# A change to a kernel

A Trainium2 kernel in raw Bass. Each change is traced through the code before it is run; then its result is given, and at the end why.

## The inputs

From the reference program:

~~~python
D_MODEL = 1024
BATCH = 1
SEQ = 256
DEPTH = 1
HEAD_DIM = 64
SB_HEADS = 8
MB_HEADS = 8
SB_WIDTH = SB_HEADS * HEAD_DIM
MB_WIDTH = MB_HEADS * HEAD_DIM
SB_QBLOCK = 128
MB_BLOCK = 256
MB_TOPK = 3
MB_QCHUNK = 64
REL_BUCKETS = 32
REL_MAX_DIST = 128
IN_WIDTH = 3 * SB_WIDTH + 3 * MB_WIDTH + 2 * D_MODEL
N_EXPERTS = 64
N_GROUPS = 8
TOPK_GROUPS = 4
TOPK_EXPERTS = 8
EXPERT_FF = 256
SHARED_FF = 256
ROUTED_SCALE = 2.5
MOE_ROW_BLOCK = 256
N_MOD = 6
EPS = 1e-6
NEG = -1e30
D_CONV = D_MODEL
CONV_WIDTH = 3
MLA_HEADS = 8
QK_NOPE = 128
QK_ROPE = 64
V_HEAD = 128
Q_LORA = 256
KV_LORA = 128
ROPE_THETA = 10000.0
Q_BLOCK = 128
MEM_LEN = 256
MEM_HEADS = 4
MEM_HEAD_DIM = D_MODEL // MEM_HEADS
N_EXPERTS_2 = 16
EXPERT_FF_2 = 1024
CAPACITY_FACTOR = 2
IN_COLS = 3 * D_CONV + Q_LORA + KV_LORA + QK_ROPE + 2 * D_MODEL
_drawn_inputs = setup_inputs
def setup_inputs(seed=0):
    out = dict(first_inputs(seed))
    for name, value in second_inputs(seed + 1).items():
        if name != "x":
            out[name + "_2"] = value
    return out
def setup_inputs(seed=0):
    import zlib
    import numpy as np
    out = dict(_drawn_inputs(seed))
    spreads = {}
    factors = {'norm_mix_g_2': 2.917,
     'conv_b_2': 4.249,
     'q_norm_g_2': 8.0,
     'kv_norm_g_2': 8.0,
     'b_gate_2': 8.0,
     'norm_mem_g_2': 8.0,
     'norm_memkv_g_2': 8.0,
     'norm_moe_g_2': 10.209,
     'norm_final_g_2': 8.031}
    for name, (base, spread) in spreads.items():
        noise = np.random.default_rng([zlib.crc32(name.encode()), seed]).standard_normal(out[name].shape)
        drawn = base * np.exp(spread * noise) if base else spread * noise
        out[name] = __import__('jax').numpy.asarray(drawn.astype(out[name].dtype))
    for name, factor in factors.items():
        out[name] = (out[name] * factor).astype(out[name].dtype)
    return out
~~~

## The kernel

This version passes the check below. Parts that the changes do not touch are left out, as marked.

~~~python
import math
from contextlib import ExitStack
import numpy as np
import concourse.bass as bass
from concourse import mybir
F32 = mybir.dt.float32
F32R = mybir.dt.float32r
I32 = mybir.dt.int32
ALU = mybir.AluOpType
ACT = mybir.ActivationFunctionType
AX = mybir.AxisListType.X
P = 128
D = 1024
KT = D // P
T = 256
# ... lines 16 to 18 left out
HEADS = 8
PAIRS = HEADS // 2
HD = 64
E1, FF1 = 64, 256
# ... lines 23 to 30 left out
STEADY = 18 + 12 * ROUNDS1
PIECES = 8
PIECE_AT = {_p: _u for _u, _p in enumerate((10, 11, 13, 14, 16, 17, 19, 20))}
UP_SH_AT, DOWN_SH_AT = 8, 22
FIRST_SLOT = [3 * _p for _p in range(6)] + [18 + 12 * _i + _m for _i in range(ROUNDS1) for _m in (0, 3, 6)]
GATES = [2] * 6 + [2, 2, 4] * ROUNDS1
REUSED = {FIRST_SLOT[_p] + GATES[_p] + 6: _u // 2 + 1 for _p, _u in PIECE_AT.items() if _u % 2}
# ... lines 38 to 43 left out
MEMH = 4
RING, SLOT = 6, 4096
# ... lines 46 to 51 stand in the diff
    VEC[_name] = (sum(n for _, n in VEC.values()), _rows)
VEC2 = {}
# ... lines 54 to 61 stand in the diff
def shape_tables():
    r = np.arange(P)
    cst = np.zeros((P, C_WIDTH), np.float32)
    cst[:, C_ID:C_ID + P] = np.eye(P)
# ... lines 66 to 72 stand in the diff
    cst[:, C_PIDX] = r
    cst[r, C_SUM1 + r % E1] = 1.0
    cst[r[r % 32 < E2], C_SUM2 + r[r % 32 < E2] % 32] = 1.0
    half = MLA_ROPE // 2
    inv = (1.0 / (10000.0 ** (np.arange(0, MLA_ROPE, 2, dtype=np.float32) / np.float32(MLA_ROPE)))).astype(np.float32)
    ang = np.arange(T, dtype=np.float32)[None, :] * inv[:, None]
    rope = np.zeros((P, R_WIDTH), np.float32)
# ... lines 80 to 98 left out
    order = np.zeros((P, S_WIDTH), np.float32)
# ... lines 100 to 105 left out
    onehot = (np.arange(32)[:, None] == bucket[None, :]).astype(np.float32)
    return {"cst": cst, "rope": rope, "buckets": onehot, "order": order}
ADA_FIRST, ADA = 4, 12
ADA_BEHIND = {2: (4,), 3: (5, 6), 4: (7, 8), 5: (9,)}
ADA_ORDER = (0, 2, 1, 3) + tuple(range(ADA_FIRST, ADA))
IN_A = {}
CHUNKS_A = [("w_ada", 512 * ADA_ORDER[_j], 512, 8) for _j in range(ADA_FIRST)]
for _c in range(10):
    IN_A[_c] = len(CHUNKS_A)
# ... lines 115 to 118 left out
CHUNKS_B = [("w_in_2", 3072, 512, 8), ("w_in_2", 0, 512, 8), ("w_in_2", 512, 512, 8), ("w_uq_2", 0, 1536, 2), ("w_ukv_2", 0, 2048, 1)]
# ... lines 120 to 129 left out
SLOT_A, NA = slots_of(CHUNKS_A, 0)
SLOT_B, NAB = slots_of(CHUNKS_B, NA)
NB = NAB - NA
NU = NA - 1
# ... lines 134 to 175 left out
def build(nc, a, out):
    ctx = ExitStack()
    with ctx:
        def sb(name, shape, dt=F32):
            return ctx.enter_context(nc.sbuf_tensor(name, shape, dt))
        def sem(name):
            return ctx.enter_context(nc.semaphore(name))
# ... lines 183 to 185 left out
        ring = nc.alloc_sbuf_tensor_at("ring", [P, RING, SLOT], F32, offset=ring_place)
        ring_r = nc.alloc_sbuf_tensor_at("ring_r", [P, RING, SLOT], F32R, offset=ring_place)
        NBUF, BUF = 13, KT * T
        sb("arena_place", [P, NBUF * BUF])
        place = nc.sbuf_base - NBUF * BUF * 4
# ... lines 191 to 204 stand in the diff
            return arena_r[:, i * BUF + off:i * BUF + off + n]
        def tiles(i, n=KT):
            return buf(i, n * T).rearrange("p (k t) -> p k t", t=T)
        ident = cst[:, C_ID:C_ID + P]
# ... lines 209 to 215 stand in the diff
        V1 = buf(4).rearrange("p (t f) -> p t f", t=TT)
        G1 = tiles(5, 16)
        merged = tiles(8)
# ... lines 219 to 225 stand in the diff
        ada_rows = [buf(6, 512, 1024), buf(6, 512, 1536)]
        late_rows = [buf(9, 512, 0), buf(9, 512, 512)]
# ... lines 228 to 233 stand in the diff
        mx1 = small[:, 0:4].rearrange("p (i t) -> p i t", i=2)
# ... lines 235 to 248 left out
        wr1 = buf(10, KT * E1).rearrange("p (k e) -> p k e", k=KT)
# ... lines 250 to 254 left out
        Pg1 = buf_r(5, TT * XW, 0).rearrange("p (t c) -> p t c", t=TT)
# ... lines 256 to 268 stand in the diff
        y_s = buf(4, D, 0)
# ... lines 270 to 279 left out
        rope = buf(10, R_WIDTH)
# ... lines 281 to 288 left out
        wr2 = wr2_flat[:, 0:KT * E2].rearrange("p (k e) -> p k e", k=KT)
        gu2_s = rt[:, 1184:1696]
        yn = tiles(4)
# ... lines 292 to 300 left out
        PARTS = {"h1": (tiles_r(0), tiles_r(1)), "O": (tiles_r(2), tiles_r(7)),
                 "merged": (tiles_r(9), tiles_r(8)), "h4": (tiles_r(2), tiles_r(1)), "conv": (tiles_r(2), tiles_r(5)),
                 "mla": (tiles_r(1), tiles_r(6)), "yn": (tiles_r(2), tiles_r(4)), "h5": (tiles_r(3), tiles_r(1)),
                 "mo": (tiles_r(3), tiles_r(2))}
# ... lines 305 to 314 stand in the diff
        mem_normed, mem_moved = sem("memory_normed"), sem("memory_moved")
        kv_in, kv_made, kv_copied = sem("memory_weights_arrived"), sem("memory_piece_made"), sem("memory_piece_copied")
# ... lines 317 to 327 stand in the diff
        bank_free = [sem(f"bank{i}_free") for i in range(BANKS + 1)]
# ... lines 329 to 332 left out
        bias_staged = sem("bias_staged")
        sb_abs, sb_soft, sb_rest, sb_arg, sb_exp, sb_a = (
            sem(n) for n in ("sb_abs_ready", "sb_softplus_ready", "sb_log_rest_ready", "sb_log_a_ready", "sb_exp_ready", "sb_a_ready"))
        at_max, at_exp, at_p_ready = sem("softmax_max_ready"), sem("softmax_exp_ready"), sem("softmax_p_ready")
# ... lines 337 to 340 left out
        x_high, x_low = sem("activation_high_ready"), sem("activation_low_ready")
        again_in = sem("x_arrived_again")
# ... lines 343 to 348 left out
        up_sh_in, up_made, up_copied = (sem(n) for n in ("shared_up_loaded", "shared_up_made", "shared_up_used"))
        y20_done = sem("first_rows_done_moe2")
        y0_done, pT_done, pT_copied, scattered = (sem(n) for n in ("y0_done", "onehot_transposed", "onehot_copied", "scattered"))
        acc_read = sem("accumulators_read")
        down_sh_in = sem("shared_down_arrived")
# ... lines 354 to 364 left out
        block = ctx.enter_context(nc.Block())
        def bank(name):
            return psum[:, AT[name][0], :]
        def full(eng, name):
            eng.wait_ge(bank_full[AT[name][0]], AT[name][1] + 1)
            return bank(name)
        def evacuated(eng, name):
            eng.wait_ge(bank_free[AT[name][0]], AT[name][1] + 1)
        def frees(ins, name):
            ins.then_inc(bank_free[AT[name][0]], 1)
        def where(chunk_id):
            part, n = chunk_id
            chunks, at, base, loads = (CHUNKS_A, SLOT_A, 0, load_a) if part == "a" else (CHUNKS_B, SLOT_B, NA, load_b)
            s = at[n] % RING
            return s, loads[s], 16 * sum(pieces(chunks[m]) for m in range(n + 1) if at[m] % RING == s)
        def pieces(spec):
            return 2 if spec[:3] == ("w_in_2", 3072, 512) else 1
        added = [buf(11, SLOT), buf(9, SLOT)]
        ORDER2 = (0, 1, "first added", "second added", 2, 3, 4, 5)
# ... lines 384 to 396 stand in the diff
                return added[1], load_x[1], 0
            s = (NA + NB + j) % RING
            return ring[:, s, :], load_b[s], sum(pieces(CHUNKS_B[m]) for m in range(len(CHUNKS_B)) if SLOT_B[m] % RING == s)
        def gate_and_up(c, first):
            if first and c == PARTED:
# ... lines 402 to 409 left out
        def _(sp):
            def load(ap, spec, done):
                name, c0, cols, k = spec
                if spec[:3] == ("w_in_2", 3072, 512):
                    dst = ap.rearrange("p (k c) -> p k c", k=k)
                    src = a[name][0].rearrange("(k p) c -> p k c", p=P)
                    sp.dma_start(dst[:, :, 0:448], src[:, :, 3072:3520]).then_inc(done, 16)
                    sp.dma_start(dst[:, :, 448:512], src[:, :, 3456:3520]).then_inc(done, 16)
                elif name == "shared_gate":
                    dst = ap[:, 0:KT * FF1].rearrange("p (k f) -> p k f", k=KT)
                    sp.dma_start(dst, a["w_gate_sh"][0].rearrange("(k p) f -> p k f", p=P)).then_inc(done, 16)
                elif spec == CHUNKS_A[IN_A[0]]:
                    dst = ap.rearrange("p (k c) -> p k c", k=k)
                    for h, landed in enumerate((first_in, done)):
                        sp.dma_start(dst[:, 4 * h:4 * h + 4, :], a[name][0, 512 * h:512 * h + 512, 0:cols].rearrange("(k p) c -> p k c", p=P))\
                          .then_inc(landed, 16)
# ... lines 426 to 439 stand in the diff
                for h in range(2) if c else halves:
# ... lines 441 to 451 stand in the diff
                    full(sp, "shg")
                else:
                    sp.wait_ge(used_a, i + ((NA if m < RING else NU) + m - RING + 1))
            def gate_or_up(m, w, e0, e1, i=0):
                reuse(m)
                c = m % RING
# ... lines 458 to 474 left out
            def quad(m, e, i=0):
                for g, w in enumerate(("w_gate_e", "w_up_e")):
# ... lines 477 to 479 left out
                down(m + 5, e[2], e[3], i)
            def experts(col, n):
                at = lambda j: slice(col + j, col + j + 1) if isinstance(col, int) else bass.ds(col + j, 1)
                return [sp.value_load(tab_i[0:1, at(j)], min_val=0, max_val=E1 - 1) for j in range(n)]
            full(sp, f"av{PAIRS - 1}")
            memory_weights(0, (0,))
            sp.dma_start(up_sh, a["w_up_sh"][0].rearrange("(k p) f -> p k f", p=P)).then_inc(up_sh_in, 16)
            pair(0, (E1 - 4, E1 - 3))
            pair(3, (E1 - 2, E1 - 1))
# ... lines 489 to 495 stand in the diff
                pair(21 + i * 12, es[2:4])
                quad(24 + i * 12, es[4:8])
            extra = sp.value_load(tab_i[0:1, PLANNED + EXTRA:PLANNED + EXTRA + 1], min_val=0, max_val=EXTRA // 4)
# ... lines 499 to 511 stand in the diff
                    dst = gate_and_up(c, first)
                    for g, w in enumerate(("w_exp_gate_2", "w_exp_up_2")):
                        src = a[w][0, i * 4 + (c // 4 + 4 * (not first))].rearrange("(p k) f -> p (k f)", p=P)
                        sp.dma_start(dst[g], src[:, (c % 4) * 2 * FF2:((c % 4) + 1) * 2 * FF2]).then_inc(landed, 16)
                else:
                    f0 = (c - 16) // 2 * 2 * P
                    rows = lambda j: a["w_exp_down_2"][0, i * 4 + (j + 4 * (not first)), f0:f0 + 2 * P, :]
                    if c < LAST_ROWS:
                        dst = place.rearrange("p (e k) -> p e k", e=2)
                        for j in range(2):
                            sp.dma_start(dst[:, j], rows(2 * (c % 2) + j).rearrange("(p k) f -> p (k f)", k=2)).then_inc(landed, 16)
                    else:
# ... lines 524 to 540 stand in the diff
                    sp.wait_ge(used_b, i * 24 + (NB + 24 + c - RING2 + 1))
                    expert2(c, i, False)
# ... lines 543 to 547 left out
        def arrived(eng, chunk_id):
            _, done, value = where(chunk_id)
            eng.wait_ge(done, value)
        def arrived_moe1(eng, m, i=None):
# ... lines 552 to 554 left out
            eng.wait_ge(load_a[s], count if i is None else i * (16 * DMAS[m]) + count)
        def arrived_moe2(eng, i, c, n=0):
            _, landed, base = slot2(c, not n)
            parts = [2] * LAST_ROWS + [4] * (24 - LAST_ROWS)
            same = lambda first, last: sum(parts[m] for m in range(last) if slot2(m, first)[1] is landed)
            if n:
# ... lines 561 to 587 stand in the diff
            def copy_out(name, dst, src=None):
                src = full(act, name) if src is None else src
                frees(A(dst, src, ACT.Copy), name)
            turns_a = [None]
            def high(k, quarters=range(4)):
                if k >= len(SPLIT):
                    return
                for q in quarters:
                    if k == 0 and q == 0:
                        act.wait_ge(first_in, 16)
                    if q == (2 if k == 0 else 0):
# ... lines 599 to 601 left out
                        if part == "a":
                            if m >= RING:
                                act.wait_ge(used_a, m - RING + 1)
                        elif m - NA < RING:
                            act.wait_ge(used_a, turns_a[0] * 6 + (STEADY + m - RING + 1 + NU - NA))
                        else:
                            act.wait_ge(used_b, m - NA - RING + 1)
                    whole, _, hi = split_views(k, q)
                    A(hi, whole, ACT.Copy).then_inc(w_high, 1)
            def x_high_part(name, half):
# ... lines 612 to 617 stand in the diff
            act.wait_ge(x_in, 16)
            for j in range(4):
# ... lines 620 to 626 stand in the diff
                act.wait_ge(act_step, count)
# ... lines 628 to 642 left out
            for c in range(6):
                high(1 + c)
                for j in range(2):
                    nm = f"in{c}_{j}"
                    if c in (0, 1, 3, 4):
                        m = 4 * (c - (c > 2)) + 2 * j
                        if m < 12:
                            act.wait_ge(bias_out, 16)
# ... lines 651 to 658 left out
            for p in range(PAIRS + 1):
# ... lines 660 to 669 left out
                if p < PAIRS:
                    act.wait_ge(sb_abs, 3 * p + 2)
# ... lines 672 to 677 stand in the diff
                          accum_out=sm1[:, i, 1:2]).then_inc(at_exp, 1)
                    nm = f"in{6 + p}_0"
                    copy_out(nm, G1[:, 4 * p:4 * p + 2, :], full(act, nm).rearrange("p (k t) -> p k t", t=T))
                if p == PAIRS:
# ... lines 682 to 685 left out
                if p < PAIRS:
                    high(7 + p, (0, 1))
                    if p:
                        full(act, f"av{p - 1}")
# ... lines 690 to 692 left out
                    nm = f"in{6 + p}_1"
# ... lines 694 to 699 stand in the diff
                act.wait_ge(merged_ready, 2 * half + 2)
# ... lines 701 to 725 left out
            def moe1_pass(p, m, gu, j, i3=0, i12=0, late=0):
                d = 2 if gu == 4 else 1
                act.wait_ge(used_a, i12 + (NU + m + gu))
# ... lines 729 to 733 left out
                if not late and p + i3 == UP_SH_AT:
                    act.wait_ge(up_made, 1)
                    act.wait_ge(mem_normed, 1)
                    A(memM, memN, ACT.Copy).then_inc(mem_moved, 1)
                u = None if late else PIECE_AT.get(p + i3)
                if u is not None:
                    act.wait_ge(kv_made, u + 1)
# ... lines 741 to 748 left out
                act.wait_ge(used_a, i12 + (NU + m + gu + d))
# ... lines 750 to 764 left out
            def squares_of_x(j, done, dst=sq[1]):
                A(dst[:, 2 * j:2 * j + 2, :], xT[:, 2 * j:2 * j + 2, :], ACT.Square).then_inc(done, 1)
            def high_pair(name, j):
                A(PARTS[name][0][:, 2 * j:2 * j + 2, :], hT[:, 2 * j:2 * j + 2, :], ACT.Copy).then_inc(x_high, 1)
            for j in range(4):
                act.wait_ge(acc_read, j + 1)
# ... lines 771 to 776 stand in the diff
                if j % 2 == 0:
                    high(kb + 1, (j, j + 1))
                squares_of_x(j, act_squares)
                for k in (2 * j, 2 * j + 1):
                    ins = A(sq_g[:, k, :], xT[:, k, :], ACT.Square, scale=vcol("final_g", k))
# ... lines 782 to 802 left out
            def latent_exp(s):
                act.wait_ge(at_max, HEADS + s + 1)
# ... lines 805 to 839 left out
            x_high_part("yn", 0)
            high(kb + 15)
            act.wait_ge(merged_ready, 8)
            x_high_part("yn", 1)
            high(kb + 16)
# ... lines 845 to 850 stand in the diff
                act.wait_ge(row_mean, n + 1)
# ... lines 852 to 858 left out
            def memory_exp(s):
                act.wait_ge(at_max, 2 * HEADS + s + 1)
# ... lines 861 to 885 left out
            act.wait_ge(at_max, 2 * HEADS + MEMH + 1)
# ... lines 887 to 895 left out
            act.sem_inc(y20_copied, 1)
            with act.Fori(0, TURNS2) as i:
                for e in range(4):
                    act.wait_ge(used_b, i * 24 + (NB + 4 * e + 4))
# ... lines 900 to 907 left out
            for j in range(4):
                act.wait_ge(acc_read, 5 + j)
                A(sq[1][:, 2 * j:2 * j + 2, :], xT[:, 2 * j:2 * j + 2, :], ACT.Square).then_inc(act_squares, 1)
# ... lines 911 to 919 left out
        def _(dve):
# ... lines 921 to 935 left out
            def x_low_part(name, half):
                hi, lo = PARTS[name]
                for q in (4 * half, 4 * half + 2):
                    k = slice(q, q + 2)
                    dve.wait_ge(x_high, 4 * PART_AT[name] + q // 2 + 1)
                    V.tensor_tensor(lo[:, k, :], WHOLE_X[name][:, k, :], hi[:, k, :].bitcast(F32), ALU.subtract).then_inc(x_low, 1)
            dve.wait_ge(vec_in, 16)
            dve.wait_ge(cst_in, 16)
            V.memset(bias_st[:, T:PAD], NEG).then_inc(bias_staged, 1)
# ... lines 945 to 954 left out
            def mean(n):
# ... lines 956 to 959 left out
                dve.sem_inc(mean_ready, 1)
# ... lines 961 to 970 left out
            def mean_of_parts(name, rstd):
# ... lines 972 to 974 left out
                dve.sem_inc(mean_ready, 1)
# ... lines 976 to 978 left out
            dve.wait_ge(x_in, 16)
# ... lines 980 to 996 left out
            for c in range(6):
# ... lines 998 to 1003 left out
                if c == 2:
                    dve.wait_ge(mem_in, 16)
# ... lines 1006 to 1014 left out
            for p in range(PAIRS + 1):
                h = 2 * p
                if p < PAIRS:
                    full(dve, f"zz{p}")
                    z = psum[:, 0:2, 0:W3]
                    dve.wait_ge(sb_abs, 3 * p + 1)
                    step(V.tensor_scalar(sc_lb, z, HD ** -0.5, 0.0, ALU.mult, ALU.min))
# ... lines 1022 to 1028 stand in the diff
                    frees(V.scalar_tensor_tensor(sc_p[:, :, P:W3], s[:, :, P:W3], HD ** -0.5, biasT[:, h:h + 2, :], ALU.mult, ALU.add),
                          f"ss{p}")
# ... lines 1031 to 1036 left out
                if p < PAIRS:
# ... lines 1038 to 1044 left out
                    dve.wait_ge(at_exp, 2 * p + 2)
# ... lines 1046 to 1052 left out
                if p:
                    ps = full(dve, f"av{p - 1}").rearrange("p (b t) -> p b t", b=2)
                    dve.wait_ge(x_high, 4 * PART_AT["O"] + p)
                    frees(V.tensor_tensor(o_lo[:, p - 1::4, :], ps, o_hi32[:, p - 1::4, :], ALU.subtract), f"av{p - 1}")
                if p < PAIRS:
# ... lines 1058 to 1063 left out
                    dve.sem_inc(sb_arg, 1)
# ... lines 1065 to 1067 left out
            dve.sem_inc(x_low, 4)
# ... lines 1069 to 1088 left out
            dve.wait_ge(again_in, 16)
# ... lines 1090 to 1125 left out
            dve.sem_inc(route_ready, 1)
            dve.wait_ge(act_func, 9)
            step(V.tensor_scalar(lg, lg, 1.0, None, ALU.add))
# ... lines 1129 to 1135 stand in the diff
            for g in range(TT * GROUPS):
# ... lines 1137 to 1184 left out
            dve.sem_inc(route_ready, 1)
# ... lines 1186 to 1228 left out
            dve.wait_ge(order_in, 16)
# ... lines 1230 to 1252 left out
            dve.sem_inc(route_ready, 1)
# ... lines 1254 to 1266 left out
            dve.sem_inc(route_ready, 1)
# ... lines 1268 to 1358 left out
            def add_accumulated(j, gate):
                if gate is None:
                    dve.wait_ge(scattered2, 4 * TURNS2 + j + 1)
                else:
                    dve.wait_ge(scattered, j + 1)
# ... lines 1364 to 1374 left out
            def low_pair(name, j):
                hi, lo = PARTS[name]
                k = slice(2 * j, 2 * j + 2)
                dve.wait_ge(x_high, 4 * PART_AT[name] + j + 1)
                V.tensor_tensor(lo[:, k, :], WHOLE_X[name][:, k, :], hi[:, k, :].bitcast(F32), ALU.subtract).then_inc(x_low, 1)
            def low_gained(j):
                hi, lo = PARTS["h4"]
                dve.wait_ge(x_high, 4 * PART_AT["h4"] + j + 1)
# ... lines 1383 to 1385 left out
                ins.then_inc(x_low, 1)
# ... lines 1387 to 1427 left out
            dve.sem_inc(q_scaled, 1)
# ... lines 1429 to 1436 left out
            dve.wait_ge(rope_in, 16)
# ... lines 1438 to 1520 left out
            for j in range(4):
# ... lines 1522 to 1526 left out
                V.tensor_tensor(yn[:, 2 * j:2 * j + 2, :], yn[:, 2 * j:2 * j + 2, :], g, ALU.add).then_inc(merged_ready, 1)
# ... lines 1528 to 1548 left out
            def row_mean_of(name, n):
# ... lines 1550 to 1552 left out
                dve.sem_inc(row_mean, 1)
# ... lines 1554 to 1567 left out
            for h in range(MEMH):
                ps = full(dve, f"mO{h}").rearrange("p (k t) -> p k t", t=T)
                dve.wait_ge(x_high, 4 * PART_AT["mo"] + h + 1)
# ... lines 1571 to 1573 left out
            dve.sem_inc(x_low, 4)
# ... lines 1575 to 1606 left out
            dve.sem_inc(route_ready, 1)
# ... lines 1608 to 1614 left out
            for ahead in (g2_copied, aT2_ready, y21_copied):
                dve.sem_inc(ahead, 1)
            with dve.Fori(0, TURNS2) as i:
# ... lines 1618 to 1642 left out
                dve.wait_ge(used_b, i * 24 + (NB + 24))
# ... lines 1644 to 1654 left out
            dve.sem_inc(row_mean, 1)
# ... lines 1656 to 1662 left out
        def _(pe):
# ... lines 1664 to 1674 left out
            def product(ps_of, w, x, arriving=None, gives=None):
# ... lines 1676 to 1678 left out
                for k in range(nk):
                    if (k0 + k) % 2 == 0:
                        pe.wait_ge(x_low, 4 * PART_AT[name] + (k0 + k) // 2 + 1)
# ... lines 1682 to 1728 left out
            def chunk(part, n, whole=True):
                name, _, cols, k = (CHUNKS_A if part == "a" else CHUNKS_B)[n]
# ... lines 1731 to 1737 left out
                return v(ring_r[:, (s + 1) % RING, :]), v(ring_r[:, s, :])
            chunk_a = lambda n, cols=None: chunk("a", n)
            chunk_b = lambda n, cols=None: chunk("b", n)
            def used(sem_, slots=2):
# ... lines 1742 to 1748 stand in the diff
            def columns(n, place=None, rows=None, gives=None):
                evacuated(pe, f"ada{n}")
# ... lines 1751 to 1757 left out
            def modulation(n, place, gives=None):
# ... lines 1759 to 1769 left out
                if ADA_FIRST < n < ADA - 2:
                    columns(n - 1, gives=(used_a, 1)).then_inc(mod_full, 1)
# ... lines 1772 to 1792 left out
            def project_by_halves(w):
                hi, lo = PARTS["h1"]
                for half in range(2):
                    for j in range(2):
                        name = f"in0_{j}"
                        ps = bank(name) if half else start(name)
                        for t in range(2):
                            c = slice((2 * j + t) * P, (2 * j + t + 1) * P)
                            for k in range(4 * half, 4 * half + 4):
                                if j == 0 and t == 0 and k % 2 == 0:
                                    pe.wait_ge(x_low, 4 * PART_AT["h1"] + k // 2 + 1)
# ... lines 1804 to 1852 left out
            for p in range(PAIRS):
                start(f"zz{p}")
                q, k = [QK[r, p, :] for r in halves], [QK[r, 4 + p, :] for r in halves]
                for i in range(2):
                    ins = mm(psum[:, i, 0:T], k[i][:, 0:P], q[i], start=True, stop=True)
                    if p and i == 0:
                        ins.then_inc(used_a, 2)
# ... lines 1860 to 1937 left out
            pe.wait_ge(wr1_in, 16)
# ... lines 1939 to 2035 left out
            def memory_piece(u):
# ... lines 2037 to 2049 left out
                ins.then_inc(kv_made, 1)
            def shared_down():
                pe.wait_ge(down_sh_in, 16)
# ... lines 2053 to 2055 left out
            def moe1_pass(p, m, j, kind, prev, i3=0, turn_i=None, copied=None, nxt=None, turned_next=None, late=0):
# ... lines 2057 to 2071 left out
                for g in range(2):
# ... lines 2073 to 2084 left out
                    ins.then_inc(used_a, gu // 2)
# ... lines 2086 to 2120 left out
                if not late and p + i3 == UP_SH_AT:
                    pe.wait_ge(up_sh_in, 16)
# ... lines 2123 to 2130 left out
                for half in range(2):
# ... lines 2132 to 2138 left out
                    if half:
                        ins.then_inc(used_a, d)
# ... lines 2141 to 2184 left out
            for j in range(4):
                scatter1(2, 2 * j, 2 * j + 2).then_inc(scattered, 1)
# ... lines 2187 to 2190 left out
            for q in range(4):
                pe.wait_ge(x_low, 4 * PART_AT["h4"] + q + 1)
# ... lines 2193 to 2243 left out
            for j in range(4):
                ps = start(f"kn{j}")
                for t in range(2):
                    c0 = (2 * j + t) * HK
                    ins = mm(ps[:, t * T:(t + 1) * T], w[:, 0, c0:c0 + MLA_NOPE], low[:, 2, :], start=True, stop=True)
                    if j == 0 and t == 0:
                        ins.then_inc(used_b, 1)
# ... lines 2251 to 2256 left out
            pe.wait_ge(rope_in, 16)
            perm = rope[:, R_PERM:R_PERM + P]
            for j in range(3):
# ... lines 2260 to 2262 left out
                for n, m in enumerate((4 + 2 * j, 5 + 2 * j) if j < 2 else (3,)):
                    ins = mm(ps[:, n * T:(n + 1) * T], perm, low[:, m, :], start=True, stop=True)
                    if j == 0 and n == 0:
                        ins.then_inc(used_b, 1)
# ... lines 2267 to 2287 left out
            def latent_turn(h, gives=None):
                pe.wait_ge(at_p_ready, HEADS + h + 1)
# ... lines 2290 to 2348 left out
            def memory_turn(h, gives=None):
                pe.wait_ge(at_p_ready, 2 * HEADS + h + 1)
# ... lines 2351 to 2385 left out
            for t in range(TT):
                if t:
                    ins.then_inc(used_b, 2)
# ... lines 2389 to 2418 left out
            pe.wait_ge(wr2_in, 16)
# ... lines 2420 to 2473 left out
            pe.sem_inc(pwT2_done, 1)
            pe.sem_inc(scattered2, 4)
            def moe2_turn(i, n):
# ... lines 2477 to 2481 left out
                for e in range(4):
# ... lines 2483 to 2487 left out
                    for c in range(4 * e, 4 * e + 4):
# ... lines 2489 to 2499 left out
                        ins.then_inc(used_b, 1)
# ... lines 2501 to 2518 left out
                for c in range(16, LAST_ROWS, 2):
# ... lines 2520 to 2523 left out
                    down_products(c - 15, lambda e: pair[e // 2][:, e % 2, 1]).then_inc(used_b, 2)
                for c in range(LAST_ROWS, 24):
                    arrived_moe2(pe, i, c, n)
                    w = slot2(c, not n)[0].rearrange("p (e f) -> p e f", e=4)
                    down_products(c - 16, lambda e: w[:, e]).then_inc(used_b, 1)
# ... lines 2529 to 2556 left out
                    done(ins, "row7")
# ... lines 2558 to 2565 stand in the diff
                vectors[0:32, off + r0:off + r0 + n] = rows.T
            else:
                vectors[:, off + r0:off + r0 + n] = rows.reshape(n, P).T
    columns = lambda v: v[0].T.reshape(KT, P, T).transpose(1, 0, 2).reshape(P, KT * T)
    return {**rest, "vectors": vectors, "x_columns": columns(rest.pop("x")), "mem_columns": columns(rest.pop("mem_2"))}
_OUTS = [((1, T, D), "float32")]
def kernel(**inputs):
    import numpy as _np
# ... lines 2574 to 2580 stand in the diff
        arrays[f"in_{name}_dram"] = x
        aps[name] = nc.dram_tensor(f"in_{name}_dram", x.shape, _mybir.dt.from_np(x.dtype), kind="ExternalInput").ap()
    out = nc.dram_tensor("out_0_dram", _OUTS[0][0], _mybir.dt.from_np(_np.dtype(_OUTS[0][1])), kind="ExternalOutput").ap()
# ... lines 2584 to 2586 left out
~~~

## The check

Each version is built for the chip and then run in the instruction-level simulator with its race detector on. The run must end, and the outputs must be finite and agree with the reference within bounds. A version can fail by a data race, a semaphore race, a deadlock, NaN or inf, wrong values, a read of memory that it has not written, or a refusal by the build. The simulator fills memory that was never written with NaN and refuses most reads of bytes that still belong to an earlier tile.

## Change 1, to the kernel above

~~~diff
--- before.py
+++ after.py
@@ -46,6 +46,7 @@
 RING2 = 8
 BANKS = 7
 PAD = 383
+ROWS_BIAS = 16
 VEC = {}
 for _name, _rows in (("c", 8), ("b_ada", 48), ("norm1_g", 8), ("norm2_g", 8), ("final_g", 8), ("norm_mix_g_2", 8),
                      ("norm_mem_g_2", 8), ("norm_memkv_g_2", 8), ("norm_moe_g_2", 8), ("norm_final_g_2", 8)):
@@ -54,8 +55,10 @@
 for _name, _rows in (("b_gate_2", 16), ("conv_w_2", 24), ("conv_b_2", 8), ("q_norm_g_2", 2), ("kv_norm_g_2", 1),
                      ("rel_bias", 8)):
     VEC2[_name] = (sum(n for _, n in VEC2.values()), _rows)
-C_ID, C_BEFORE, C_ONES, C_BEFORE2, C_AFTER, C_IOTA, C_SEL, C_PIDX, C_SUM1, C_SUM2 = 0, 128, 256, 384, 512, 640, 768, 769, 770, 834
-C_WIDTH = 850
+VEC2_AT = sum(n for _, n in VEC.values())
+VEC_WIDTH = VEC2_AT + sum(n for _, n in VEC2.values())
+C_ID, C_BEFORE, C_ONES, C_AFTER, C_IOTA, C_SEL, C_PIDX, C_SUM1, C_SUM2 = 0, 128, 256, 384, 512, 640, 641, 642, 706
+C_WIDTH = 722
 S_MUL, S_KEY, S_CAP, S_MULR, S_KEYR, S_RANK = 0, 1, 2, 3, 3 + E1, 3 + 2 * E1
 S_WIDTH = S_RANK + PLANNED
 R_COS, R_SIN, R_PERM, R_WIDTH = 0, 256, 512, 640
@@ -66,7 +69,6 @@
     before = (r[:, None] < r[None, :]).astype(np.float32)
     cst[:, C_BEFORE:C_BEFORE + P] = before
     cst[:, C_ONES:C_ONES + P] = 1.0
-    cst[:, C_BEFORE2:C_BEFORE2 + P] = before
     cst[:, C_AFTER:C_AFTER + P] = before.T
     cst[:, C_IOTA:C_IOTA + P] = r[None, :]
     cst[::32, C_SEL] = 1.0
@@ -191,14 +193,14 @@
         arena = nc.alloc_sbuf_tensor_at("arena", [P, NBUF * BUF], F32, offset=place)
         arena_r = nc.alloc_sbuf_tensor_at("arena_r", [P, NBUF * BUF], F32R, offset=place)
         cst = sb("constants", [P, C_WIDTH])
-        vec = sb("vectors", [P, 256])
+        vec = sb("vectors", [P, VEC_WIDTH])
         mod = sb("mod", [P, 48])
         items = sb("items", [P, 2, TT, ITEMS])
         small = sb("small", [P, 64])
-        rbias = sb("router_bias_rows", [P, E1])
+        added_place = sb("added_place", [P, SLOT])
         tab_i = sb("item_table", [1, ITEMS], I32)
         psum = ctx.enter_context(nc.psum_tensor("psum", [P, 8, 512], F32))
-        bias_table = nc.dram_tensor("bias_table", (HEADS, PAD), F32, kind="Internal").ap()
+        bias_table = nc.dram_tensor("bias_table", (HEADS, ROWS_BIAS, PAD), F32, kind="Internal").ap()
         def buf(i, n=BUF, off=0):
             return arena[:, i * BUF + off:i * BUF + off + n]
         def buf_r(i, n=BUF, off=0):
@@ -209,7 +211,6 @@
         before = cst[:, C_BEFORE:C_BEFORE + P]
         after = cst[:, C_AFTER:C_AFTER + P]
         ones = cst[:, C_ONES:C_ONES + P]
-        mask3 = cst[:, C_BEFORE:C_BEFORE + 3 * P]
         iota = cst[:, C_IOTA:C_IOTA + P]
         xT, hT = tiles(0), tiles(1)
         QK = tiles(2, 16)
@@ -219,7 +220,8 @@
         memK, memV = tiles(11), buf(12).rearrange("p (t f) -> p t f", t=TT)
         memN, memM = memK, tiles(1)
         sq, sq_g, sq_mem = [tiles(8), tiles(9)], tiles(7), tiles(12)
-        kv_w = [[buf(i).rearrange("p (k c) -> p k c", k=4) for i in (4, 7)] for c in range(PIECES // 2)]
+        kv_w = [[buf(i).rearrange("p (k c) -> p k c", k=4) for i in (4,)] + [added_place[:, 0:BUF].rearrange("p (k c) -> p k c", k=4)]
+                for c in range(PIECES // 2)]
         up_sh = buf(12).rearrange("p (k f) -> p k f", k=KT)
         csil = buf(6, 8, 256)
         cs32 = items.rearrange("p a t i -> p (a t i)")[:, 0:256].rearrange("p (k c) -> p k c", k=KT)
@@ -228,6 +230,8 @@
         onehot = buf(6, T, 768)
         bias_st = buf(2, PAD)[0:HEADS, :]
         biasT = buf(10).rearrange("p (h c) -> p h c", h=HEADS)
+        def bias_rows(p0):
+            return bass.AP(bias_table.tensor, P - 1 - p0, [[PAD - 1, ROWS_BIAS], [PAD * ROWS_BIAS, HEADS], [1, T]])
         W3 = 3 * P
         sc_L, sc_lb, sc_a, sc_p, sc_pT = (buf(8, 2 * W3, 2 * i * W3).rearrange("p (h c) -> p h c", h=2) for i in range(5))
         sc_lr = sc_L
@@ -256,13 +260,14 @@
         Pw1 = [buf(5, T, (3 + i) * T).rearrange("p (t c) -> p t c", t=TT) for i in range(3)]
         PT1 = [buf_r(9, T, (4 + i) * T) for i in range(3)]
         order = buf(10, S_WIDTH, 1536)
+        rbias = buf(10, E1, 1792)
         rT = buf(10, 512, 512)
         y_hi, y_lo = buf_r(6, D, 0), buf_r(6, D, D)
         y_hi32 = y_hi.bitcast(F32)
         sil1, aT1 = buf(10, 256, 1024), buf(10, 256, 1280)
         wslot = small[:, 48:51]
         xg = buf(3, KT * P).rearrange("p (k c) -> p k c", k=KT)
-        down_sh = buf(7).rearrange("p (k c) -> p k c", k=2)
+        down_sh = added_place[:, BUF:SLOT].rearrange("p (k c) -> p k c", k=2)
         shg_s, sha = (buf(10, 512, o).rearrange("p (k t) -> p k t", t=T) for o in (0, 512))
         rt = buf(7)
         gu_s = buf(5, 512, 1536)
@@ -305,10 +310,10 @@
         WHOLE_X = {"h1": hT, "merged": merged, "h4": hT, "conv": gbT, "mla": oT, "yn": yn, "h5": hT}
         PART_AT = {x: i for i, x in enumerate(PARTS)}
         def vcol(name, k):
-            table, off = (VEC, 0) if name in VEC else (VEC2, P)
+            table, off = (VEC, 0) if name in VEC else (VEC2, VEC2_AT)
             return vec[:, off + table[name][0] + k:off + table[name][0] + k + 1]
         def vcols(name):
-            table, off = (VEC, 0) if name in VEC else (VEC2, P)
+            table, off = (VEC, 0) if name in VEC else (VEC2, VEC2_AT)
             return vec[:, off + table[name][0]:off + table[name][0] + table[name][1]]
         vec_in, x_in, mem_in, cst_in = sem("vectors_arrived"), sem("x_arrived"), sem("mem_arrived"), sem("constants_arrived")
         tables_in, x_squared = sem("small_tables_arrived"), sem("x_squared")
@@ -317,11 +322,13 @@
         bias_out, bias_in = sem("bias_rows_written"), sem("bias_table_arrived")
         order_in = sem("order_constants_arrived")
         wr1_in, rope_in, wr2_in = sem("router1_arrived"), sem("rope_arrived"), sem("router2_arrived")
+        rbias_in = sem("router_bias_arrived")
         out_done = sem("output_written")
         load_a = [sem(f"ring_slot{i}_loaded_a") for i in range(RING)]
         load_b = [sem(f"ring_slot{i}_loaded_b") for i in range(RING)]
         load_x = [sem(f"added_slot{i}_loaded") for i in range(RING2 - RING)]
         first_in = sem("first_input_half_loaded")
+        load_ahead = sem("block_ahead_loaded")
         load_once, load_parted = sem("first_turn_slot_loaded"), sem("first_turn_parted_slot_loaded")
         used_a, used_b = sem("chunks_used_a"), sem("chunks_used_b")
         bank_full = [sem(f"bank{i}_full") for i in range(BANKS + 1)]
@@ -384,13 +391,16 @@
         once = buf(5, SLOT)
         parted = (buf(8), buf(1))
         LAST_ROWS = 22
-        ONCE, PARTED = RING2, RING2 + 1
+        AHEAD, ONCE, PARTED = 0, RING2 + 1, RING2 + 2
+        AHEAD_BEFORE = 9
         def slot2(c, first):
+            if first and c == AHEAD:
+                return added_place, load_ahead, 0
             if first and c == ONCE:
                 return once, load_once, 0
             if first and c == PARTED:
                 return None, load_parted, 0
-            j = ORDER2[(c - 2 * (not first or c > PARTED)) % RING2]
+            j = ORDER2[(c - 1 - 2 * (not first or c > PARTED)) % RING2]
             if j == "first added":
                 return added[0], load_x[0], 0
             if j == "second added":
@@ -426,14 +436,6 @@
                 else:
                     sp.dma_start(ap[:, 0:k * cols].rearrange("p (k c) -> p k c", k=k),
                                  a[name][0, :, c0:c0 + cols].rearrange("(k p) c -> p k c", p=P)).then_inc(done, 16)
-            sp.dma_start(vec[:, :], a["vectors"]).then_inc(vec_in, 16)
-            sp.dma_start(xT, a["x_columns"].rearrange("p (k t) -> p k t", t=T)).then_inc(x_in, 16)
-            for n, spec in enumerate(CHUNKS_A):
-                if SLOT_A[n] >= RING:
-                    sp.wait_ge(used_a, SLOT_A[n] - RING + 1)
-                load(ring[:, SLOT_A[n] % RING, :], spec, load_a[SLOT_A[n] % RING])
-                if n == IN_A[3]:
-                    sp.dma_start(memN, a["mem_columns"].rearrange("p (k t) -> p k t", t=T)).then_inc(mem_in, 16)
             def memory_weights(c, halves=()):
                 if c:
                     sp.wait_ge(kv_made, 2 * c)
@@ -441,11 +443,22 @@
                     src = a["w_mem_kv_2"][0, 512 * h:512 * h + 512, 512 * c:512 * c + 512]
                     sp.dma_start(kv_w[c][h], src.rearrange("(k p) c -> p k c", p=P))\
                       .then_inc(kv_in, 16)
+            sp.dma_start(vec[:, :], a["vectors"]).then_inc(vec_in, 16)
+            sp.dma_start(xT, a["x_columns"].rearrange("p (k t) -> p k t", t=T)).then_inc(x_in, 16)
+            for n, spec in enumerate(CHUNKS_A):
+                if SLOT_A[n] >= RING:
+                    sp.wait_ge(used_a, SLOT_A[n] - RING + 1)
+                load(ring[:, SLOT_A[n] % RING, :], spec, load_a[SLOT_A[n] % RING])
+                if n == IN_A[9]:
+                    memory_weights(0, (1,))
+                    sp.dma_start(down_sh, a["w_down_sh"][0].rearrange("(k p) c -> p k c", p=P)).then_inc(down_sh_in, 16)
+                if n == IN_A[3]:
+                    sp.dma_start(memN, a["mem_columns"].rearrange("p (k t) -> p k t", t=T)).then_inc(mem_in, 16)
+                    sp.wait_ge(bias_out, 16)
+                    for p0 in range(0, P, ROWS_BIAS):
+                        sp.dma_start(biasT[p0:p0 + ROWS_BIAS], bias_rows(p0)).then_inc(bias_in, 16)
             def reuse(m):
-                if REUSED.get(m) == PIECES // 2:
-                    sp.wait_ge(kv_made, PIECES)
-                    sp.dma_start(down_sh, a["w_down_sh"][0].rearrange("(k p) c -> p k c", p=P)).then_inc(down_sh_in, 16)
-                elif m in REUSED:
+                if m in REUSED and REUSED[m] < PIECES // 2:
                     memory_weights(REUSED[m])
             def released(m, i):
                 if m == RING - 1:
@@ -489,7 +502,6 @@
             sp.wait_ge(table_ready, 1)
             for j in range(4):
                 pair(6 + 3 * j, [sp.value_load(tab_i[0:1, 4 + 2 * j + h:5 + 2 * j + h], min_val=0, max_val=E1 - 1) for h in range(2)])
-            memory_weights(0, (1,))
             for i in range(ROUNDS1):
                 es = experts(i * 8 + 12, 8)
                 pair(18 + i * 12, es[0:2])
@@ -499,13 +511,6 @@
             turns = sp.snap(extra + 1)
             with sp.Fori(0, turns) as i:
                 quad(STEADY, experts(i * 4 + (PLANNED - 4), 4), i * 6)
-            for n, spec in enumerate(CHUNKS_B):
-                m = SLOT_B[n] - NA
-                if m < RING:
-                    sp.wait_ge(used_a, turns * 6 + (NU + STEADY + m - RING + 1))
-                else:
-                    sp.wait_ge(used_b, m - RING + 1)
-                load(ring[:, SLOT_B[n] % RING, :], spec, load_b[SLOT_B[n] % RING])
             def expert2(c, i, first):
                 place, landed, _ = slot2(c, first)
                 if c < 16:
@@ -524,17 +529,26 @@
                         dst = place.rearrange("p (e f) -> p e f", e=4)
                         for j in range(4):
                             sp.dma_start(dst[:, j], rows(j).rearrange("(p k) f -> p k f", k=2)[:, c % 2]).then_inc(landed, 16)
-            for c in range(24):
+            for n, spec in enumerate(CHUNKS_B):
+                if n == AHEAD_BEFORE:
+                    expert2(AHEAD, 0, True)
+                m = SLOT_B[n] - NA
+                if m < RING:
+                    sp.wait_ge(used_a, turns * 6 + (NU + STEADY + m - RING + 1))
+                else:
+                    sp.wait_ge(used_b, m - RING + 1)
+                load(ring[:, SLOT_B[n] % RING, :], spec, load_b[SLOT_B[n] % RING])
+            for c in range(AHEAD + 1, 24):
                 if c == ONCE:
                     full(sp, "mla3")
                 elif c == PARTED:
                     full(sp, "gN3")
                 elif c > PARTED:
-                    sp.wait_ge(used_b, NB + c - RING2 - 1 + 2 * (c > 2 * RING2 + 1))
-                elif ORDER2[c] in ("first added", "second added"):
+                    sp.wait_ge(used_b, NB + c - RING2 - 1 + 2 * (c > PARTED + RING2))
+                elif ORDER2[c - 1] in ("first added", "second added"):
                     full(sp, "mO3")
                 else:
-                    sp.wait_ge(used_b, NB + ORDER2[c] - RING + 1)
+                    sp.wait_ge(used_b, NB + ORDER2[c - 1] - RING + 1)
                 expert2(c, 0, True)
             with sp.Fori(0, TURNS2 - 1) as i:
                 for c in range(24):
@@ -561,27 +575,6 @@
                 eng.wait_ge(landed, i * (16 * same(False, 24)) + 16 * (base + same(True, 24) + same(False, c + 1)))
             else:
                 eng.wait_ge(landed, 16 * (base + same(True, c + 1)))
-        @block.gpsimd
-        def _(pool):
-            pool.dma_start(onehot[0:32, :], a["buckets"]).then_inc(tables_in, 16)
-            pool.dma_start(rbias[:, :], a["router_bias"][0:1, :].to_broadcast([P, E1])).then_inc(tables_in, 16)
-            pool.wait_ge(bias_staged, 2)
-            pool.dma_start(bias_table, bias_st).then_inc(bias_out, 16)
-            pool.wait_ge(bias_out, 16)
-            arrived(pool, ("a", IN_A[0]))
-            for p in range(P):
-                pool.dma_start(biasT[p:p + 1], bias_table[:, P - 1 - p:P - 1 - p + T].unsqueeze(0)).then_inc(bias_in, 16)
-            evacuated(pool, "in9_1")
-            pool.dma_start(xT, a["x_columns"].rearrange("p (k t) -> p k t", t=T)).then_inc(again_in, 16)
-            pool.wait_ge(at_exp, HEADS)
-            pool.dma_start(wr1, a["w_router"][0].rearrange("(k p) e -> p k e", p=P)).then_inc(wr1_in, 16)
-            full(pool, f"av{PAIRS - 1}")
-            pool.dma_start(order, a["order"]).then_inc(order_in, 16)
-            pool.wait_ge(scattered, 4)
-            pool.dma_start(rope, a["rope"]).then_inc(rope_in, 16)
-            pool.wait_ge(x_low, 4 * PART_AT["yn"] + 4)
-            evacuated(pool, "mix0")
-            pool.dma_start(wr2, a["w_router_2"][0].rearrange("(k p) e -> p k e", p=P)).then_inc(wr2_in, 16)
         @block.scalar
         def _(act):
             A = nc.scalar.activation
@@ -612,6 +605,7 @@
                 for q in (4 * half, 4 * half + 2):
                     k = slice(q, q + 2)
                     A(PARTS[name][0][:, k, :], WHOLE_X[name][:, k, :], ACT.Copy).then_inc(x_high, 1)
+            act.dma_start(onehot[0:32, :], a["buckets"]).then_inc(tables_in, 16)
             act.dma_start(cst[:, :], a["cst"]).then_inc(cst_in, 16)
             act.wait_ge(vec_in, 16)
             A(csil, vcols("c"), ACT.Silu).then_inc(csil_ready, 1)
@@ -620,7 +614,8 @@
                 A(sq[1][:, 2 * j:2 * j + 2, :], xT[:, 2 * j:2 * j + 2, :], ACT.Square).then_inc(x_squared, 1)
             copy_out("rel", bias_st[:, 0:T], full(act, "rel")[0:HEADS, 0:T])
             evacuated(act, "rel")
-            act.sem_inc(bias_staged, 1)
+            act.wait_ge(bias_staged, 1)
+            act.dma_start(bias_table, bias_st.unsqueeze(1).to_broadcast([HEADS, ROWS_BIAS, PAD])).then_inc(bias_out, 16)
             def rms_act(count, rstd):
                 act.wait_ge(mean_ready, count)
                 A(rstd, rstd, ACT.Ln).then_inc(act_step, 1)
@@ -672,6 +667,10 @@
                     act.wait_ge(cst_in, 16)
                     A(sc_L, sc_L, ACT.Ln, bias=ones[:, 0:1]).then_inc(sb_abs, 1)
                     act.wait_ge(at_max, 2 * p + 2)
+                    if p == PAIRS - 1:
+                        act.dma_start(wr1, a["w_router"][0].rearrange("(k p) e -> p k e", p=P)).then_inc(wr1_in, 16)
+                        act.dma_start(order, a["order"]).then_inc(order_in, 16)
+                        act.dma_start(rbias, a["router_bias"][0:1, :].to_broadcast([P, E1])).then_inc(rbias_in, 16)
                     for i in range(2):
                         A(sc_p[:, i, 0:P], sc_p[:, i, 0:P], ACT.Exp, bias=mx1[:, i, 0:1], accum_out=sm1[:, i, 0:1])
                         A(sc_p[:, i, P:W3], sc_p[:, i, P:W3], ACT.Exp, bias=mx1[:, i, 1:2],
@@ -694,6 +693,7 @@
                     copy_out(nm, G1[:, 4 * p + 2:4 * p + 4, :], full(act, nm).rearrange("p (k t) -> p k t", t=T))
             high(11, (2, 3))
             evacuated(act, "in9_1")
+            act.dma_start(xT, a["x_columns"].rearrange("p (k t) -> p k t", t=T)).then_inc(again_in, 16)
             for q in (0, 2, 1, 3):
                 A(G1[:, 4 * q:4 * q + 4, :], G1[:, 4 * q:4 * q + 4, :], ACT.Sigmoid).then_inc(gates_ready, 1)
             for half in range(2):
@@ -771,6 +771,8 @@
                 for k in (2 * j, 2 * j + 1):
                     ins = A(PARTS["h4"][0][:, k, :], xT[:, k, :], ACT.Copy, scale=g_both[:, k:k + 1])
                 ins.then_inc(x_high, 1)
+                if j == 3:
+                    act.dma_start(rope, a["rope"]).then_inc(rope_in, 16)
                 if j < 2:
                     high(kb, (2 + j,))
             for j in range(4):
@@ -845,6 +847,8 @@
             high(kb + 17)
             for j in range(4):
                 act.wait_ge(u5_ready, j + 1)
+                if j == 0:
+                    act.dma_start(wr2, a["w_router_2"][0].rearrange("(k p) e -> p k e", p=P)).then_inc(wr2_in, 16)
                 high_pair("h5", j)
                 squares_of_x(j, mix_squares)
             def row_rstd_act(n):
@@ -1022,7 +1026,7 @@
                     full(dve, f"ss{p}")
                     s = psum[:, 2:4, 0:W3]
                     if p == 0:
-                        dve.wait_ge(bias_in, 16 * P)
+                        dve.wait_ge(bias_in, 16 * (P // ROWS_BIAS))
                     else:
                         full(dve, f"pT{p - 1}")
                     V.scalar_tensor_tensor(sc_p[:, :, 0:P], s[:, :, 0:P], HD ** -0.5, biasT[:, h:h + 2, P:T], ALU.mult, ALU.add)
@@ -1129,7 +1133,7 @@
             after_step()
             step(V.reciprocal(sc, lg))
             after_step()
-            dve.wait_ge(tables_in, 32)
+            dve.wait_ge(rbias_in, 16)
             for t in range(TT):
                 step(V.tensor_tensor(ch[:, t * E1:(t + 1) * E1], sc[:, t * E1:(t + 1) * E1], rbias[:, :], ALU.add))
             after_step()
@@ -1742,7 +1746,7 @@
                 pe.sem_inc(sem_, slots)
             pe.wait_ge(cst_in, 16)
             pe.wait_ge(vec_in, 16)
-            pe.wait_ge(tables_in, 32)
+            pe.wait_ge(tables_in, 16)
             ps = start("rel")
             done(mm(ps[0:HEADS, 0:T], vcols("rel_bias")[0:32, :], onehot[0:32, :], start=True, stop=True), "rel")
             sel_col = cst[:, C_SEL:C_SEL + 1]
@@ -2558,8 +2562,8 @@
             assert opened == JOBS + JOBS2, [x for x in zip(opened, JOBS + JOBS2) if x[0] != x[1]][:3]
 def laid_out(inputs):
     rest = {n: np.asarray(v) for n, v in inputs.items()}
-    vectors = np.zeros((P, 2 * P), np.float32)
-    for table, off in ((VEC, 0), (VEC2, P)):
+    vectors = np.zeros((P, VEC_WIDTH), np.float32)
+    for table, off in ((VEC, 0), (VEC2, VEC2_AT)):
         for name, (r0, n) in table.items():
             rows = rest.pop(name)
             if name == "rel_bias":
@@ -2574,7 +2578,7 @@
     import concourse.bacc as _bacc
     from concourse import mybir as _mybir
     from concourse.bass_utils import run_bass_kernel_spmd as _run
-    nc = _bacc.Bacc("TRN2", target_bir_lowering=False, num_devices=1)
+    nc = _bacc.Bacc("TRN2", target_bir_lowering=False, num_devices=1, dynamic_dma_scratch_size=1024)
     arrays, aps = {}, {}
     for name, value in {**laid_out(inputs), **shape_tables()}.items():
         x = _np.ascontiguousarray(value)
~~~

### Trace

**Step 1, the diff hunk by hunk.**
- Constants: adds `ROWS_BIAS`, `VEC2_AT` and `VEC_WIDTH`; drops `C_BEFORE2` and `mask3`; shifts the later columns.
- Memory: `rbias` moves into buf 10. `added_place` (4096 floats) is new. `vec` shrinks. `bias_table` becomes (8, 16, 383).
- `kv_w[c][1]` and `down_sh` move from buf 7 to `added_place`.
- New semaphores `rbias_in` and `load_ahead`. `slot2` gets `AHEAD`; `ONCE` becomes 9 and `PARTED` 10.
- SP: bias reads, half 1 of the memory weights and `down_sh` are issued inside the CHUNKS_A loop. `reuse` is reduced. Chunk 0 of the second MoE is loaded within CHUNKS_B. The waits are re-indexed.
- The gpsimd block is removed and its DMAs move to ACT or SP.
- DVE and PE waits: `bias_in` 128, `rbias_in` 16, `tables_in` 16.
- `laid_out` follows the new widths; the scratch size becomes 1024.

**Step 2, does SBUF still fit?** Ring 6·4096·4 = 98304 and arena 13·2048·4 = 106496 give 204800 bytes. Before: `cst` 3400, `vec` 1024, `mod` 192, `small` 256 and `rbias` 256 make 209928. With 16384 of scratch out of 229376 the limit is about 212,800, so about 2,900 bytes remain for `items` and `tab_i`. After: VEC is 8+48+64 = 120 columns and VEC2 is 16+24+8+2+1+8 = 59, so `vec` is 179·4 = 716. The sum is 204800+16384+2888+716+192+256 = 225236. With a scratch of 1024 the limit is about 228,200, leaving about 2,950. That is 52 bytes more room than the fitting version had; rounding each tensor to 32 bytes keeps the room larger. The scratch holds SWDGE rings, and the removed block held the printed gpsimd DMAs. The Trainium skill's page on DMA says HWDGE does not use those rings.

**Step 3, constants.** IOTA is 512 to 640, SEL 640, PIDX 641, SUM1 642 to 706, SUM2 706 to 722, equal to `C_WIDTH`. No printed line uses `mask3` or `C_BEFORE2` after the change; unprinted uses cannot be judged. `vcol`, `vcols` and `laid_out` agree on `VEC2_AT` = 120.

**Step 4, the bias table written by ACT.** ACT copies `rel` into `bias_st[:, 0:T]`, and `evacuated(act, "rel")` waits for that copy's own increment. `act.wait_ge(bias_staged, 1)` waits for DVE's memset of columns 256 to 382. Both source parts are complete. The source is [8, 16 with step 0, 383] and the destination is contiguous; repeating a source is allowed.

**Step 5, does `bias_rows` read the right elements?** Partition p0+j, head h, column t reads h·6128 + j·382 + 127 − p0 + t. This equals h·16·383 + j·383 + (127 − p) + t, so it is copy j at the old shift. The largest index, p0=0, j=15, h=7, t=255, is 127+5730+42896+255 = 49008, below 49024. Eight DMAs give 128, which is what DVE awaits with `16 * (P // ROWS_BIAS)`. Only the full total is used, so partial counts cannot mislead it. The DRAM read follows `sp.wait_ge(bias_out, 16)`.

**Step 6, can SP deadlock there?** `bias_out` needs PE's `rel`, which needs `cst_in`, `vec_in` and `tables_in` 16. ACT issues `onehot` and `cst` before its first wait, and SP issues `vec` and `xT` before the chunk loop. DVE's memset needs only `vec_in` and `cst_in`. No part of the chain needs a chunk after IN_A[3].

**Step 7, does buf 10 get overwritten too early?** At p = 3 ACT waits `at_max` 8, then loads `wr1` (0:512), `order` (1536 up) and `rbias` (1792:1856). DVE's adds with `biasT` for heads 6 and 7 precede the maxima, and VectorE is strict FIFO. The removed wait `at_exp` 8 was fed by exponentials behind the same `at_max`. `order` is 131+PLANNED wide and stays below 1792 if PLANNED is at most 125. The roughly 2,900 bytes bound ITEMS at about 145; 12 + 8·ROUNDS1 appears well under 125, although its value is unprinted. `aT1` ends at 1536. DVE reads `rbias` after `rbias_in` 16.

**Step 8, the other moved loads.** `xT` is reloaded after `evacuated(act, "in9_1")`, the old condition. `rope` is issued after `acc_read` 4, and DVE waits `scattered` j+1 first, so it inherits the old gate. `wr2` moves behind `u5_ready` 1; its former gates were `x_low` of yn and `mix0`. The lines that produce `u5_ready` are left out. A residual following the mix product would imply both, but no printed line proves it.

**Step 9, memory weights.** Could early half 1 satisfy a wait meant for half 0? A piece contracts all 1024 rows, so it needs both halves, and columns pair up as pieces 2c and 2c+1. The count in `memory_piece` is left out; a full count of 32(c+1) is independent of arrival order. Reloads of both halves wait `kv_made` 2c. `down_sh` sits in columns 2048:4096, disjoint from half 1, and now needs no release because its bytes are new. Skipping REUSED value 4 drops only that former load.

**Step 10, chunk 0 ahead.** `expert2(AHEAD, 0, True)` overwrites `kv_w` half 1 and `down_sh`. SP has already passed `used_a` waits at turns·6+NU+STEADY+…, which cover every planned pass, including pass 22 with `shared_down` and piece pass 20. Their readers are PE matmuls in program order, and matmuls complete in order. Two DMAs raise `load_ahead` to 32; `arrived_moe2` computes 16·(0+2) = 32. Index 9 must exist in CHUNKS_B; five entries are printed, and further entries stand in the omitted lines.

**Step 11, slot arithmetic.** First turn: c=1 maps to 0, c=8 to 7, c=9 is ONCE, c=10 PARTED, c=11 to 0, c=18 to 7, c=19 to 0 and c=23 to 4. c=11 waits NB+2, exactly after chunk 1. c=18 waits NB+9, after chunk 8. c=19 waits NB+19−9+2 = NB+12, after chunk 11. c=23 waits NB+16, after chunk 15. The next turn's c=0 maps to (−3)%8 = 5, last held by c=16, and waits NB+17; paired increments make that NB+18, which is safe. Its c=7 maps to 4, held by c=23, and waits NB+24. A whole turn is 24 = 3·8, so later turns repeat. The added slots now serve c=3 and c=4, gated by `mO3` through `ORDER2[c - 1]`; ring entries use NB+j−5 as before.

**Step 12, shifted early buffers.** `once` still waits `mla3`, and `parted` still waits `gN3`. Chunks 9 and 10 both belong to expert 2 and use gate/up layouts, so `gate_and_up` handles 10 through the `PARTED` name. Waits are in increasing order of consumption.

**Step 13, weighing.** Slots, counts, addresses and space all close on printed lines. The riskiest new access is the load of chunk 0 over `down_sh`, closed by the `used_a` waits of the CHUNKS_B loop. The unproven remainder is the gate of `wr2` and unprinted uses of removed names; a race would be the likeliest miss. The forecast is that the version passes.

Verdict before the run: it passes the check (chance of passing: 77 in 100).

### Result

The version passed the check. It also gave the right result on a Trainium2 chip.

## Why change 1 passed

A near version failed with a data race:

~~~text
RaceCondition: Single-core race (core 0)
READ(arena_51) without proper synchronization with prior op WRITE(arena_51) that updates memory_weights_arrived to 16, but this READ only waited on memory_weights_arrived >= 0. The prior op is SDMA packets on HWDGE queue of SP (qSPDynamicHW) engines 0,1,2,3,4,5,6,7,8,9,10,11,12,13,14,15 (#32 on engine 0).
Prior Instruction I-104 :  SP DMACopy out=[dt.float32@arena_51_set+8192:[[26624, 128], [512, 4], [1, 512]]] in=[dt.float32@in_w_mem_kv_2_dram_set:[[2048, 128], [262144, 4], [1, 512]]] queue=qSPDynamicHW mode=Copy oob_is_err=True cce_op=AluOpType.bypass single_packet=False ant_dge_precooked=True  update:S[memory_weights_arrived]+=16
[cut]
~~~

From that version to this one:

~~~diff
--- before.py
+++ after.py
@@ -451,6 +451,5 @@
                 load(ring[:, SLOT_A[n] % RING, :], spec, load_a[SLOT_A[n] % RING])
                 if n == IN_A[9]:
-                    memory_weights(0, (0, 1))
-                    sp.dma_start(up_sh, a["w_up_sh"][0].rearrange("(k p) f -> p k f", p=P)).then_inc(up_sh_in, 16)
+                    memory_weights(0, (1,))
                     sp.dma_start(down_sh, a["w_down_sh"][0].rearrange("(k p) c -> p k c", p=P)).then_inc(down_sh_in, 16)
                 if n == IN_A[3]:
@@ -496,4 +495,7 @@
                 at = lambda j: slice(col + j, col + j + 1) if isinstance(col, int) else bass.ds(col + j, 1)
                 return [sp.value_load(tab_i[0:1, at(j)], min_val=0, max_val=E1 - 1) for j in range(n)]
+            full(sp, f"av{PAIRS - 1}")
+            memory_weights(0, (0,))
+            sp.dma_start(up_sh, a["w_up_sh"][0].rearrange("(k p) f -> p k f", p=P)).then_inc(up_sh_in, 16)
             pair(0, (E1 - 4, E1 - 3))
             pair(3, (E1 - 2, E1 - 1))
~~~

The place that could most easily have broken is the first memory-weight load. `kv_w[0]` half 0 is `buf(4)`, the same bytes as attention's `V1 = buf(4)...`. Half 1 is `added_place[:, 0:BUF]`, a new allocation that no earlier phase uses. So only half 1 can move up to `IN_A[9]`. Half 0 stays after `full(sp, f"av{PAIRS - 1}")`, the wait for the last attention product, and `up_sh` in `buf(12)` stays there too.

The near version issued `memory_weights(0, (0, 1))` inside the chunk loop. Its message names I-104, an SP copy to `arena_51_set+8192`. With arena rows of 26624 = 13·2048 floats, 8192 = 4·2048 is the start of `buf(4)`, so this is half 0. The racing read waited for `memory_weights_arrived >= 0`, meaning it did not wait for this load. The message does not print the reader; it is likely an attention read of `V1`.

The rule comes from the message and the code: a DMA into reused bytes that another engine's compute read last needs a wait that covers that reader. The `kv_in` increment protects only readers of the new weights. In this version `av3` protects half 0, and half 1 and `down_sh` need no release because their memory is fresh. The near version's early `up_sh` load was not the access reported; whether it races is not run.

The trace in hindsight. Step 9 decided the moved loads, but only in part. It closed `down_sh` as fresh bytes, yet never asked why half 0 must stay late, and no step names `full(sp, f"av{PAIRS - 1}")` or the overlap with `V1`.

Step 13 is false in "Slots, counts, addresses and space all close on printed lines": steps 7, 9 and 10 leave `ROUNDS1`, the `kv_in` count and `CHUNKS_B[9]` unprinted. The other recounted figures hold: 225236 bytes, highest index 49008, waits NB+2, NB+9, NB+12 and NB+16.

Steps 8 to 10 rested partly on left-out lines, and step 7 on a guess about `ROUNDS1`. The pass settles for the simulator that the build fits, that the removed names are not needed, and that the `wr2` load did not race.

To carry over. When a prefetch is moved earlier, map each half of its destination to its earlier tenants: a half in fresh memory may move, while a half in a reused buffer that another engine's compute read last must stay behind a wait for that reader.
